# A change to a kernel

A Trainium2 kernel in Tile for eight cores. Each change is traced through the code before it is run; then its result is given, and at the end why.

## The inputs

From the reference program:

~~~python
D_MODEL = 1024
BATCH = 1
SEQ = 1024
DEPTH = 2
CHUNK = 64
N_MIXERS = 2
EPS = 1e-6
GDN_QK_HEADS = 8
GDN_V_HEADS = 16
GDN_HEAD_DIM = 128
GDN_QK_WIDTH = GDN_QK_HEADS * GDN_HEAD_DIM
GDN_V_WIDTH = GDN_V_HEADS * GDN_HEAD_DIM
GDN_CONV_CH = 2 * GDN_QK_WIDTH + GDN_V_WIDTH
GDN_IN_WIDTH = GDN_CONV_CH + GDN_V_WIDTH + 2 * GDN_V_HEADS
CONV_WIDTH = 4
FOX_HEADS = 16
FOX_HEAD_DIM = 64
FOX_WIDTH = FOX_HEADS * FOX_HEAD_DIM
FOX_IN_WIDTH = 4 * FOX_WIDTH + FOX_HEADS
Q_BLOCK = 128
N_LAYERS_A = (DEPTH + 1) // 2
N_LAYERS_B = DEPTH // 2
kernel_name = "hybrid_gdn_fox_adaln_trunk"
_drawn_inputs = setup_float32
def setup_float32(seed: int = 0) -> dict:
    key = jax.random.key(0)
    ks = jax.random.split(key, 20)
    nrm = jax.random.normal
    D = D_MODEL
    dt = jnp.exp(jax.random.uniform(ks[7], (N_LAYERS_A, GDN_V_HEADS),
                                    minval=np.log(1e-3), maxval=np.log(1e-1)))
    return {
        "x": nrm(ks[0], (BATCH, SEQ, D), jnp.float32),
        "c": nrm(ks[1], (BATCH, D), jnp.float32),
        "norm_w": 1.0 + 0.1 * nrm(ks[2], (DEPTH, D), jnp.float32),
        "ada_w": 0.5 * D ** -0.5 * nrm(ks[3], (DEPTH, D, 3 * D), jnp.float32),
        "ada_b": 0.02 * nrm(ks[4], (DEPTH, 3 * D), jnp.float32),
        "a_w_in": D ** -0.5 * nrm(ks[5], (N_LAYERS_A, D, GDN_IN_WIDTH), jnp.float32),
        "a_conv_w": CONV_WIDTH ** -0.5 * nrm(ks[6], (N_LAYERS_A, CONV_WIDTH, GDN_CONV_CH), jnp.float32),
        "a_A_log": jnp.log(jax.random.uniform(ks[8], (N_LAYERS_A, GDN_V_HEADS), minval=1.0, maxval=16.0)),
        "a_dt_bias": dt + jnp.log(-jnp.expm1(-dt)),
        "a_norm_w": 1.0 + 0.1 * nrm(ks[9], (N_LAYERS_A, GDN_HEAD_DIM), jnp.float32),
        "a_w_out": GDN_V_WIDTH ** -0.5 * nrm(ks[10], (N_LAYERS_A, GDN_V_WIDTH, D), jnp.float32),
        "b_w_in": D ** -0.5 * nrm(ks[11], (N_LAYERS_B, D, FOX_IN_WIDTH), jnp.float32),
        "b_f_bias": jax.random.uniform(ks[12], (N_LAYERS_B, FOX_HEADS), minval=1.0, maxval=5.0),
        "b_qn_w": 1.0 + 0.1 * nrm(ks[13], (N_LAYERS_B, FOX_HEAD_DIM), jnp.float32),
        "b_kn_w": 1.0 + 0.1 * nrm(ks[14], (N_LAYERS_B, FOX_HEAD_DIM), jnp.float32),
        "b_w_out": FOX_WIDTH ** -0.5 * nrm(ks[15], (N_LAYERS_B, FOX_WIDTH, D), jnp.float32),
        "final_norm_w": 1.0 + 0.1 * nrm(ks[16], (D,), jnp.float32),
    }
def setup_float32(seed=0):
    import zlib
    import numpy as np
    out = dict(_drawn_inputs(seed))
    spreads = {}
    factors = {'ada_b': 3.057, 'b_qn_w': 8.0, 'b_kn_w': 8.0}
    for name, (base, spread) in spreads.items():
        noise = np.random.default_rng([zlib.crc32(name.encode()), seed]).standard_normal(out[name].shape)
        drawn = base * np.exp(spread * noise) if base else spread * noise
        out[name] = __import__('jax').numpy.asarray(drawn.astype(out[name].dtype))
    for name, factor in factors.items():
        out[name] = (out[name] * factor).astype(out[name].dtype)
    return out
def setup_inputs():
    return {k: jnp.asarray(v).astype(jnp.bfloat16) for k, v in setup_float32(0).items()}
~~~

## The kernel

This version passes the check below. Parts that the changes do not touch are left out, as marked.

~~~python
import numpy as np
import ml_dtypes
import concourse.bass as bass
import concourse.tile as tile
from concourse import mybir
from concourse.replica_groups import get_dma_mask_from_physical, logical_to_physical_core_id
from concourse.libnrt import CoreAddress
BF = mybir.dt.bfloat16
F32 = mybir.dt.float32
A = mybir.ActivationFunctionType
O = mybir.AluOpType
AX = mybir.AxisListType
GROUPS = [list(range(8))]
EPS = 1e-6
NEG = -1e30
SHARD = ("core_a", "core_b", "hbm")
LNEXP = "natural_log_exp_and_others"
SILU = "silu_and_others"
def input_shard_spec():
    return {
        "ada_w": (None, None, SHARD),
        "ada_b": (None, SHARD),
        "a_A_log": (None, SHARD),
        "a_dt_bias": (None, SHARD),
    }
# ... lines 26 to 41 left out
def kernel(tc, ins, outs):
    nc = tc.nc
    V, S, G, T = nc.vector, nc.scalar, nc.gpsimd, nc.tensor
    out = outs[0]
    nosync = mybir.DependencyInfo(mybir.DependencyClass.NoSync, mybir.DependencyReason.DATA)
    def after(a, b):
        tc.add_manual_dep(a.ins, b.ins.name, nosync, reason="order")
# ... lines 49 to 53 left out
    with tc.sbuf_pool(name="main", bufs=1) as pool, tc.sbuf_pool(name="work", bufs=2) as wk, tc.psum_pool(name="psum", bufs=6) as pp:
        cur_pool = [pool]
        def sb(shape, dt, name, tag=None):
            return cur_pool[0].tile(shape, dt, name=name, tag=tag or name)
        def mb(shape, dt, name, tag=None):
            return pool.tile(shape, dt, name=name, tag=tag or name)
        pa_cm = tc.sbuf_pool(name="pa", bufs=1)
        pa = pa_cm.__enter__()
        def sa(shape, dt, name, tag=None):
            return pa.tile(shape, dt, name=name, tag=tag or name)
        def ps(dt=F32):
            t = pp.tile([128, 512] if dt is F32 else [128, 1024], dt, tag="ps", name="ps")
            return t
        def pl():
            return pp.tile([128, 512], F32, tag="pl", name="pl", bufs=2)
        def w(shape, dt, tag):
            return wk.tile(shape, dt, tag=tag, name=tag)
# ... lines 71 to 91 left out
        Q = nc.sync
        cwd = ins["a_conv_w"][0]
        gpid = nc.gpsimd.partition_id()
        G.dma_start(out=vrow[25:29, :], in_=cwd[:, bass.ds(gpid * 128 + 1024, 128)])
        G.dma_start(out=vrow[29:33, :], in_=cwd[:, bass.ds(gpid * 128, 128)])
# ... lines 97 to 106 left out
        def rstd_from(dst, src_ps, scale, eps):
            tv = dst
            S.activation(tv, src_ps, A.Ln, bias=epst[:, {EPS: 0, EPS * EPS * 128: 1}[eps]:][:, 0:1], scale=scale)
            S.activation(dst, tv, A.Exp, scale=-0.5)
        def normT(xt, xtb_sq, dst_rs, tagp):
            p_ = ps()
            for k in range(8):
                T.matmul(p_[:, 0:128], ones, xtb_sq[:, k, :], start=(k == 0), stop=(k == 7))
            rstd_from(dst_rs, p_[:, 0:128], 1.0 / 1024, EPS)
# ... lines 116 to 136 left out
        NR = 41
        modl, scl = [], []
        def mods_mm(i):
            pm = ps()
            for j in range(3):
                for k in range(8):
                    T.matmul(pm[:, j:j + 1], ada[:, i, k, j * 128:j * 128 + 128], cond[:, k:k + 1], start=(k == 0), stop=(k == 7))
            modp = sb([128, 3], F32, f"modp{i}")
            V.tensor_tensor(out=modp[:], in0=pm[:, 0:3], in1=vec[:, 16 + 3 * i:19 + 3 * i], op=O.add)
            return modp
        def mods_ex(i, modp):
            modg = sb([128, 8, 3], F32, f"modg{i}")
            with tc.collective(replica_groups=GROUPS, shared_outs=[modg[:]], sems=1, stream=f"m{i}") as cc:
                (r_,) = cc.sems
                n_ = cc.remote_dma_broadcast_einops(modg[:], modp[:], remote_sem=r_, repeat="R p f -> S p R f")
                cc.wait_inc(r_, n_, acquire=[modg[:]])
            ml = sb([128, 24], F32, f"modl{i}")
            V.tensor_copy(ml[:].rearrange("p (r j) -> p r j", j=3), modg[:])
            sc_ = sb([128, 8], F32, f"scl{i}")
            V.scalar_tensor_tensor(out=sc_[:], in0=ml[:, 8:16], scalar=1.0, in1=vec[:, 8 * i:8 * i + 8], op0=O.add, op1=O.mult)
            modl.append(ml)
            scl.append(sc_)
        def warm(n):
            p_ = ps()
            for i in range(n):
                T.matmul(p_[:].rearrange("p (i c) -> p i c", i=4), ident, ones.unsqueeze(1).to_broadcast([128, 4, 128]), start=True, stop=True)
        P = [None] * 4
# ... lines 164 to 169 left out
        def sq(r, on_dve=False):
            junk = w([128, 1024], BF, "rsw")
            if on_dve:
                V.tensor_tensor_reduce(out=junk[:], in0=xr[:, r], in1=xr[:, r], scale=1.0, scalar=0.0, op0=O.mult, op1=O.add, accum_out=ssx[:, 0, r:r + 1])
            else:
                S.activation(junk[:], xr[:, r], A.Square, accum_out=ssx[:, 0, r:r + 1])
        def rs(r2):
            s2 = slice(2 * r2, 2 * r2 + 2)
            S.activation(ssx[:, 1, s2], ssx[:, 0, s2], A.Ln, scale=1.0 / 1024, bias=epst[:, 0:1])
            S.activation(ssx[:, 2, s2], ssx[:, 1, s2], A.Exp, scale=-0.5)
        def dg_(r2):
            for r in (2 * r2, 2 * r2 + 1):
                V.tensor_scalar(out=dgr[:, r], in0=ident, scalar1=ssx[:, 2, r:r + 1], scalar2=None, op0=O.mult)
        def rs_T(r2):
            p_ = ps()
            s2 = slice(2 * r2, 2 * r2 + 2)
            T.matmul(p_[:, 0:256], ones, dgr[:, s2].rearrange("p r t -> p (r t)"), start=True, stop=True)
            S.copy(rsb[:, s2].rearrange("p r t -> p (r t)"), p_[:, 0:256])
        def x_T(r):
            pt = ps(BF)
            for k in range(8):
                T.transpose(pt[:, k * 128:k * 128 + 128], xr[:, r, k * 128:k * 128 + 128], ident)
            return pt
        def x_N(r, pt):
            V.tensor_tensor(out=xgv[:, r], in0=pt[:].rearrange("p (k t) -> p k t", k=8), in1=rsb[:, r].unsqueeze(1).to_broadcast([128, 8, 128]), op=O.mult)
        shb = sb([128, 2, 8], BF, "shb")
        bvec = sb([128, 6], F32, "bvec")
        def bias_mm(blk, col):
            p_ = ps()
            for k in range(8):
                T.matmul(p_[:, 0:2], wA[:, k, col:col + 128], shb[:, :, k], start=(k == 0), stop=(k == 7))
            V.tensor_reduce(out=bvec[:, blk:blk + 1], in_=p_[:, 0:2], axis=AX.X, op=O.add)
        def w_scale(E_, col, n):
            v = wA[:, :, col:col + n]
            E_.tensor_tensor(out=v, in0=v, in1=scl[0][:].unsqueeze(2).to_broadcast([128, 8, n]), op=O.mult)
        acc = {}
        def proj_r(blk, col, r, ev=True):
            if r % 4 == 0:
                acc[blk] = pl()
            for k in range(8):
                T.matmul(acc[blk][:, (r % 4) * 128:(r % 4) * 128 + 128], wA[:, k, col:col + 128], xgv[:, r, k, :], start=(r % 4 == 0 and k == 0), stop=(k == 7), skip_group_check=True)
            if r == 3 and ev:
                acc_ev(blk)
            if r == 7 and ev:
                acc_ev7(blk)
        def acc_ev7(blk):
            V.tensor_scalar(out=P[blk][:, 515:1027], in0=acc[blk][:], scalar1=bvec[:, blk:blk + 1], scalar2=None, op0=O.add)
        def acc_ev(blk):
            S.activation(P[blk][:, 3:515], acc[blk][:], A.Identity, bias=bvec[:, blk:blk + 1])
# ... lines 219 to 299 left out
        p_ = ps()
        for k in range(8):
            for part in range(2):
                T.matmul(p_[:, 0:4], shb[:, part, k:k + 1].to_broadcast([128, 128]), wA[:, k, 768:772], start=(k == 0 and part == 0), stop=(k == 7 and part == 1))
        V.tensor_copy(bab[:], p_[:, 0:4])
        V.tensor_tensor(out=bab[:, 2:4], in0=bab[:, 2:4], in1=dtb[:], op=O.add)
        w_scale(V, 768, 4)
        pba = ps()
        def ba_r(n):
            for k in range(8):
                T.matmul(pba[:, n * 4:n * 4 + 4], xgv[:, n, k, :], wA[:, k, 768:772], start=(k == 0), stop=(k == 7))
# ... lines 311 to 321 left out
        def diags(a, b):
            for i in range(a, b):
                V.tensor_scalar(out=diag[:, i], in0=ident, scalar1=vec[:, 25 + i:26 + i], scalar2=None, op0=O.mult)
# ... lines 325 to 333 left out
        def proj_mm(p_, col, hf, ks):
            for k in ks:
                T.matmul(p_[:].rearrange("p (r t) -> p r t", r=4), wA[:, k, col:col + 128], xgv[:, hf * 4:hf * 4 + 4, k, :], start=(k == 0), stop=(k == 7))
# ... lines 337 to 361 left out
        def conv_mm(blk, hf, p_=None):
            p_ = p_ or ps()
            for tau in range(4):
                T.matmul(p_[:], diag[:, (1 - blk) * 4 + tau], P[blk][:, tau + hf * 512:tau + hf * 512 + 512], start=(tau == 0), stop=(tau == 3))
            return p_
        def conv_act(blk, hf, p_):
            S.activation(skd[blk][:, hf * 512:hf * 512 + 512], p_[:], A.Silu)
# ... lines 369 to 393 left out
        def decay_mm(j):
            p_ = ps()
            for i in range(4):
                ix = j * 4 + i
                for part in range(2):
                    T.matmul(p_[:, i * 128:i * 128 + 128], lgs[:, part, ix:ix + 1].to_broadcast([128, 128]), ub, start=(i == 0 and part == 0), stop=False, skip_group_check=True)
            pR[j] = p_
        def decay_E(j):
            S.activation(Eb[:, j * 4:j * 4 + 4, :].rearrange("p i c -> p (i c)"), pR[j][:], A.Exp)
        def mask_mm(j):
            T.matmul(pR[j][:].rearrange("p (i c) -> p i c", i=4), ident, mneg_kq.unsqueeze(1).to_broadcast([128, 4, 128]), start=False, stop=True, skip_group_check=True)
# ... lines 405 to 429 left out
        def kkT(j):
            pG = pl()
            for i in range(4):
                sl = slice((j * 4 + i) * 128, (j * 4 + i) * 128 + 128)
                T.matmul(pG[:, i * 128:i * 128 + 128], sk1[:, sl], sk1[:, sl], start=True, stop=True)
            pGs.append(pG)
# ... lines 436 to 445 left out
        def zfill(n=1):
            for _ in range(n):
                if zfills:
                    zfills.pop(0)()
        fst = {}
        def f_proj(key, col, hf, part, done):
            def go():
                if part == 0:
                    fst[key, hf] = pl() if key[0] == "z" else ps()
                p_ = fst[key, hf]
                proj_mm(p_, col, hf, range(part * 4, part * 4 + 4))
                if part == 1:
                    done(p_)
            return go
        def f_vconv(n2):
            def go():
                p_ = ps()
                for i in range(4):
                    n, h = n2 * 2 + i // 2, i % 2
                    for tau in range(4):
                        T.matmul(p_[:, i * 128:i * 128 + 128], P[2 + h][:, n * 128 + tau:n * 128 + tau + 128], diag[:, 8 + h * 4 + tau], start=(tau == 0), stop=(tau == 3))
                S.activation(uwr[:, n2 * 4:n2 * 4 + 4, 0:128], p_[:].rearrange("p (i c) -> p i c", i=4), A.Silu)
                us = uwr[:, n2 * 4:n2 * 4 + 4, 0:128].rearrange("p (n h) c -> p n h c", h=2)
                G.tensor_tensor(out=us, in0=us, in1=rk[:, 3, n2 * 2:n2 * 2 + 2].unsqueeze(2).unsqueeze(3).to_broadcast([128, 2, 2, 128]), op=O.mult)
            return go
        def f_ktok():
            pt = ps(BF)
            for n in range(8):
                T.transpose(pt[:, n * 128:n * 128 + 128], sk1[:, n * 128:n * 128 + 128], ident)
            S.copy(ktok[:].rearrange("p n d -> p (n d)"), pt[:])
            for j in range(2):
                kb_ = ktok[:, j * 4:j * 4 + 4].unsqueeze(2).to_broadcast([128, 4, 2, 128])
                for dst, sc_ in ((uwr[:, j * 8:j * 8 + 8, 128:256], eg), (kdat[:, j * 8:j * 8 + 8, 0:128], ekd)):
                    G.tensor_tensor(out=dst.rearrange("p (n h) c -> p n h c", h=2), in0=kb_,
                                    in1=sc_[:, j * 8:j * 8 + 8].rearrange("p (n h) -> p n h", h=2).unsqueeze(3).to_broadcast([128, 4, 2, 128]), op=O.mult)
        def f_qk(j):
            def go():
                pQ = ps()
                for i in range(4):
                    sl = slice((j * 4 + i) * 128, (j * 4 + i) * 128 + 128)
                    T.matmul(pQ[:, i * 128:i * 128 + 128], sk1[:, sl], sk0[:, sl], start=True, stop=True)
                qks = w([128, 512], BF, "qks")
                S.activation(qks[:], pQ[:], A.Copy, scale=-1.0)
                G.tensor_tensor(out=kdat[:, j * 8:j * 8 + 8, 128:256].rearrange("p (n h) c -> p n h c", h=2),
                                in0=qks[:].rearrange("p (n c) -> p n c", n=4).unsqueeze(2).to_broadcast([128, 4, 2, 128]),
                                in1=dec[:, j * 8:j * 8 + 8, :].rearrange("p (n h) c -> p n h c", h=2), op=O.mult)
            return go
        def f_xT():
            pt = ps(BF)
            for k in range(8):
                T.transpose(pt[:, k * 128:k * 128 + 128], xrow[:, k * 128:k * 128 + 128], ident)
            S.copy(xT[:].rearrange("p k t -> p (k t)"), pt[:])
        xT = sb([128, 8, 128], BF, "xT")
        def p_done(blk, hf):
            return lambda p_: S.activation(P[blk][:, 3 + hf * 512:515 + hf * 512], p_[:], A.Identity, bias=bvec[:, blk:blk + 1])
        def z_done(h, hf):
            return lambda p_: S.activation(zT[:, h, hf * 512:hf * 512 + 512], p_[:], A.Silu, bias=bvec[:, 4 + h:5 + h])
        for hf in range(2):
            for h in range(2):
# ... lines 505 to 511 left out
        for h in range(2):
            for hf in range(2):
                for part in range(2):
                    zfills.append(f_proj(("z", h), 512 + h * 128, hf, part, z_done(h, hf)))
        fills.insert(5, lambda: mods_ex(1, mods_mm(1)))
        fills.insert(6, f_xT)
        def fill(n=1):
            for _ in range(n):
                if fills:
                    fills.pop(0)()
# ... lines 522 to 531 left out
        S.activation(rk[:, 3], rk[:, 2], A.Exp, scale=0.5)
        fill(2)
        kkT(1)
        proj_r(0, 0, 4)
        proj_r(0, 0, 5)
        BT = sa([128, 16, 128], BF, "BT")
        Z = sa([128, 16, 128], BF, "Z", "Z")
        X = sa([128, 16, 128], BF, "X")
# ... lines 540 to 548 left out
        def tr_X(j):
            pt = ps(BF)
            for i in range(8):
                T.transpose(pt[:, i * 128:i * 128 + 128], Z[:, j * 8 + i], ident)
            S.copy(X[:, j * 8:j * 8 + 8].rearrange("p i c -> p (i c)"), pt[:])
        def f_conv(hf):
            def go():
                if hf == 0:
                    S.preload_act_table_set(SILU)
                conv_act(0, hf, conv_mm(0, hf))
            return go
# ... lines 560 to 564 left out
        S.activation(P[0][:, 515:1027], acc[0][:], A.Identity, bias=bvec[:, 0:1])
        fill(1)
        tr_X(1)
        for li, b in enumerate((2, 4, 8, 16, 32, 64)):
# ... lines 569 to 573 left out
            def hv(t, js, s):
                return t[:, js].rearrange("p i (k two b) -> p i k two b", two=2, b=b)[:, :, :, s, :]
            def pv4(p_):
                return p_[:].rearrange("p (i k b) -> p i k b", i=8, b=b)
            for j in range(2):
# ... lines 579 to 584 left out
                if j == 1 or li == 0:
                    fill(1 + (li in (1, 2, 5)))
            for j in range(2):
                js = slice(j * 8, j * 8 + 8)
                if li < 5:
# ... lines 590 to 592 left out
                    for i in range(8):
                        ix = j * 8 + i
                        T.matmul(p2[:, i * 64:i * 64 + 64].rearrange("p (k b) -> p k b", b=b), Z[:, ix], Yl[:, ix].rearrange("p (k two b) -> p k two b", two=2, b=b)[:, :, 0, :], start=(j == 0 and i == 0), stop=(i == 7), skip_group_check=True)
                    if j:
                        S.copy(hv(X, js, 0), pv4(p2))
# ... lines 598 to 603 left out
                V.tensor_tensor(out=hv(Z, js, 1), in0=hv(Z, js, 1), in1=pv4(p3), op=O.add)
                if j == 1 and li < 5:
                    fill(1 + (li == 3))
                if j == 0 and li >= 4:
                    zfill()
            if li == 2:
# ... lines 610 to 617 left out
        MQ = uwr
        def do_uw(j):
            p_ = ps()
            for i in range(2):
                ix = j * 2 + i
                T.matmul(p_[:, i * 256:i * 256 + 256], Z[:, ix], uwr[:, ix], start=True, stop=True)
            dst = uw[:, j * 2:j * 2 + 2].rearrange("p i f -> p (i f)")
            if j % 2 == 0:
                V.tensor_copy(dst, p_[:])
            else:
                S.copy(dst, p_[:])
        def do_mq(j):
            p2 = ps()
            for i in range(2):
                ix = j * 2 + i
                T.matmul(p2[:, i * 256:i * 256 + 256], uw[:, ix, 128:256], kdat[:, ix], start=True, stop=True)
            pv_ = p2[:].rearrange("p (i f) -> p i f", i=2)
            jx = slice(j * 2, j * 2 + 2)
            S.copy(MQ[:, jx, 0:128], pv_[:, :, 0:128])
            V.tensor_tensor(out=MQ[:, jx, 128:256], in0=pv_[:, :, 128:256], in1=qd[:, jx], op=O.add)
        do_uw(0)
        do_uw(1)
        fill(99)
        zfill()
        dg = sa([128, 8, 128], BF, "dg", "P2")
# ... lines 643 to 645 left out
        def gate_b(hf):
            p_ = ps()
            T.matmul(p_[:], ones, dg[:, hf * 4:hf * 4 + 4].rearrange("p k c -> p (k c)"), start=True, stop=True)
            V.tensor_copy(gb[:, hf * 512:hf * 512 + 512], p_[:])
# ... lines 650 to 660 left out
        def step(n):
            for h in range(2):
                ix = n * 2 + h
                p_ = ps()
                T.matmul(p_[:, 0:128], kdat[:, ix, 0:128], uw[:, ix, 0:128], start=True, stop=(n == 0))
                if n > 0:
                    T.matmul(p_[:, 0:128], MQ[:, ix, 0:128], St[:, ix], start=False, stop=True)
                    V.scalar_tensor_tensor(out=St[:, ix + 2], in0=St[:, ix], scalar=egl[:, ix:ix + 1], in1=p_[:, 0:128], op0=O.mult, op1=O.add)
                else:
                    V.tensor_copy(St[:, ix + 2], p_[:, 0:128])
        tzo = sa([128, 4, 512], BF, "tzo", "X")
        def do_o(n4, h):
            p_ = ps() if n4 else pl()
            for i in range(4):
                n = n4 * 4 + i
                ix = n * 2 + h
                o_ = p_[:, i * 128:i * 128 + 128]
                T.matmul(o_, uw[:, ix, 0:128], kdat[:, ix, 128:256], start=True, stop=(n == 0))
                if n > 0:
                    T.matmul(o_, St[:, ix], MQ[:, ix, 128:256], start=False, stop=True)
            sq_ = w([128, 512], BF, "sqo")
            S.activation(sq_[:], p_[:], A.Square)
            return p_, sq_
        def gate_o(n4, h, st):
            V.scalar_tensor_tensor(out=tzo[:, n4 * 2 + h], in0=st[0][:], scalar=anw[:, 0:1], in1=zT[:, h, n4 * 512:n4 * 512 + 512], op0=O.mult, op1=O.mult)
        def fin_o(n4, sts):
            pns = []
            for h in range(2):
                pn = ps()
                T.matmul(pn[:], ones, sqqe[:, n4 * 512:n4 * 512 + 512], start=True, stop=False)
                T.matmul(pn[:], ones, sts[h][1][:], start=False, stop=True)
                pns.append(pn)
            for h in range(2):
                S.activation(rso[:, n4 * 2 + h], pns[h][:], A.Ln, bias=epst[:, 1:2], scale=1.0 / 128)
                if n4:
                    exp_o(n4, (h,))
        def exp_o(n4, hs=range(2)):
            for h in hs:
                S.activation(rsb_o[:, n4 * 2 + h], rso[:, n4 * 2 + h], A.Exp, scale=-0.5)
        def out_o(n4, h):
            V.tensor_tensor(out=og[:, n4 * 4:n4 * 4 + 4, h, :], in0=tzo[:, n4 * 2 + h].rearrange("p (n c) -> p n c", n=4),
                            in1=rsb_o[:, n4 * 2 + h].rearrange("p (n c) -> p n c", n=4), op=O.mult)
# ... lines 703 to 741 left out
        ENG = mybir.EngineType
        ms3 = tc.manual_schedule(engines={ENG.PE, ENG.Activation, ENG.DVE})
        ms3.__enter__()
        qa, ka, vo, nmz = [], [], [], []
        for h in range(2):
            qa.append(sb([128, 1024], BF, f"qa{h}"))
            ka.append(sb([128, 1024], BF, f"ka{h}"))
            vo.append(sb([128, 8, 128], BF, f"vo{h}"))
            nmz.append(sb([128, 8, 65], BF, f"nmz{h}"))
# ... lines 751 to 753 left out
        for h in range(2):
            G.memset(qa[h][64:128, :], 0.0)
            G.memset(ka[h][64:128, :], 0.0)
            G.memset(qa[h][64:68, :], 1.0)
            G.memset(qa[h][64:65, :], 0.0)
            G.memset(nmz[h][:], 0.0)
            G.memset(vo[h][:], 1.0)
        warm(15)
        def scale_wo2(k):
            V.tensor_tensor(out=wo2[:, k], in0=wo2[:, k], in1=gb[:], op=O.mult)
# ... lines 764 to 769 left out
        def o_mm(d4, i, h):
            for r in range(8):
                T.matmul(pds[i][:, d4 * 128:d4 * 128 + 128], wo[:, 2 * r + h, d4 * 512 + i * 128:d4 * 512 + i * 128 + 128], oR[h][:, r], start=(h == 0 and d4 == 0 and r == 0), stop=(h == 1 and r == 7), skip_group_check=True)
        for d4 in range(2):
            for i in range(4):
# ... lines 775 to 780 left out
                V.scalar_tensor_tensor(out=x1[:, d], in0=p_, scalar=modl[0][:, 16 + d:17 + d], in1=xT[:, d], op0=O.mult, op1=O.add)
                S.activation(sq1[:, d], x1[:, d], A.Square)
                if d > 1:
                    T.matmul(pn1[:, 0:128], ones, sq1[:, d - 2], start=(d == 2), stop=False)
        T.matmul(pn1[:, 0:128], ones, sq1[:, 6], start=False, stop=False)
        warm(2)
        T.matmul(pn1[:, 0:128], ones, sq1[:, 7], start=False, stop=True)
        warm(6)
        wBz = mb([128, 8, 1024], BF, "wBz", "wo")
        nc.sync.dma_start(out=wBz[:], in_=ins["b_w_in"][0, :, 3072:4096].rearrange("(k p) n -> p k n", p=128))
        rs1 = sb([128, 128], F32, "rs1")
        rstd_from(rs1[:], pn1[:, 0:128], 1.0 / 1024, EPS)
        h2n = sb([128, 8, 128], BF, "h2n")
        h2 = sb([128, 8, 128], BF, "h2")
        qkw = sb([128, 1], F32, "qkw")
        V.scalar_tensor_tensor(out=qkw[:], in0=vec[:, 23:24], scalar=0.125, in1=vec[:, 24:25], op0=O.mult, op1=O.mult)
        for k in range(8):
            V.scalar_tensor_tensor(out=h2n[:, k], in0=x1[:, k], scalar=scl[1][:, k:k + 1], in1=rs1[:], op0=O.mult, op1=O.mult)
            S.activation(h2[:, k], h2n[:, k], A.Identity, bias=modl[1][:, k:k + 1])
        x1h = sb([128, 8, 128], BF, "x1h")
        G.tensor_copy(x1h[:], x1[:])
        def a2a(dst, src, stream):
            with tc.collective(replica_groups=GROUPS, shared_outs=[dst], sems=1, stream=stream) as cc:
                (r_,) = cc.sems
                n_ = cc.remote_dma_broadcast_einops(dst, src, remote_sem=r_, rearrange="R p S f -> S p R f")
                cc.wait_inc(r_, n_, acquire=[dst])
        sQK = [sb([128, 8, 128], BF, "sQ"), sb([128, 8, 128], BF, "sK")]
        sV = sb([128, 8, 128], BF, "sV")
        sF = sb([128, 8, 4], BF, "sF")
        rQK = [sb([128, 8, 128], BF, "rQ"), sb([128, 8, 128], BF, "rK")]
        rV = sb([128, 8, 128], BF, "rV")
        rF = sb([128, 8, 4], BF, "rF")
        def qk_mm(p_, qi, pr, k, first):
            i = pr % 4
            T.matmul(p_[:, i * 128:i * 128 + 128], wB[:, k, qi * 1024 + pr * 128:qi * 1024 + pr * 128 + 128], h2[:, k], start=first, stop=(k == 7), skip_group_check=True)
        def qk_n1(p_, act=False):
            sq_ = w([128, 512], BF, "sqo")
            if act:
                S.activation(sq_[:], p_[:], A.Square)
            else:
                cp = w([128, 512], BF, "ot")
                V.tensor_copy(cp[:], p_[:])
                V.tensor_tensor(out=sq_[:], in0=cp[:], in1=cp[:], op=O.mult)
            return sq_
        def qk_n2(qi, g4, sq_, split=False):
            pn = ps()
            T.matmul(pn[:], bones, sq_[:], start=True, stop=True)
            rs = pb.tile([128, 512], F32, tag=f"rsq{g4}", name="rsq")
            if split:
                S.activation(rs[:], pn[:], A.Ln, bias=epst[:, 0:1], scale=1.0)
                return rs
            rstd_from(rs[:], pn[:], 1.0, EPS)
            return rs
        def qk_n3(qi, g4, p_, rs):
            dst = sQK[qi][:, g4 * 4:g4 * 4 + 4, :]
            pv_ = p_[:].rearrange("p (s t) -> p s t", s=4)
            rv = rs[:].rearrange("p (s t) -> p s t", s=4)
            if qi == 0:
                V.scalar_tensor_tensor(out=dst, in0=pv_, scalar=qkw[:, 0:1], in1=rv, op0=O.mult, op1=O.mult)
            else:
                V.tensor_tensor(out=dst, in0=pv_, in1=rv, op=O.mult)
        pq = [ps(), ps()]
        for k in range(8):
            for pr in range(8):
                qk_mm(pq[pr // 4], 0, pr, k, k == 0 and pr % 4 == 0)
        pf = ps()
        for k in range(8):
            T.matmul(pf[:, 0:16], h2[:, k], wB[:, k, 3072:3088], start=(k == 0), stop=(k == 7))
        fin = sb([128, 16], F32, "fin")
        V.tensor_tensor(out=fin[:], in0=pf[:, 0:16], in1=fb[:], op=O.add)
        fab = sb([128, 16], F32, "fab")
        V.scalar_tensor_tensor(out=fab[:], in0=fin[:], scalar=-1.0, in1=fin[:], op0=O.mult, op1=O.min)
        sqa = qk_n1(pq[0], True)
        sqb = qk_n1(pq[1], True)
        S.activation(fab[:], fab[:], A.Exp)
        S.activation(fab[:], fab[:], A.Ln, bias=1.0)
        sBf = sb([128, 16], F32, "sBf")
        V.scalar_tensor_tensor(out=sBf[:], in0=fin[:], scalar=0.0, in1=fab[:], op0=O.min, op1=O.subtract)
        sBfv = sBf[:].rearrange("p (s h) -> p s h", h=2)
        V.tensor_copy(sF[:, :, 0:2], sBfv)
        V.tensor_tensor(out=sF[:, :, 2:4], in0=sBfv, in1=sF[:, :, 0:2], op=O.subtract)
        a2a(rF[:], sF[:], "f")
        pk = [ps(), ps()]
        def k_mm(prs):
            for pr in prs:
                for k in range(8):
                    qk_mm(pk[pr // 4], 1, pr, k, k == 0 and pr % 4 == 0)
        k_mm((0, 1))
        na = qk_n2(0, 0, sqa)
        nb = qk_n2(0, 1, sqb)
        k_mm((2, 3))
        sqk0 = qk_n1(pk[0])
        qk_n3(0, 0, pq[0], na)
        qk_n3(0, 1, pq[1], nb)
        a2a(rQK[0][:], sQK[0][:], "q")
        k_mm((4, 5, 6))
        nc_ = qk_n2(1, 0, sqk0, True)
        pc = ps()
        for part in range(2):
            T.matmul(pc[:, 0:16].rearrange("p (n h) -> p n h", h=2), ub, rF[:, :, 2 * part:2 * part + 2], start=(part == 0), stop=False, skip_group_check=True)
        for n in range(7):
            for part in range(2):
                T.matmul(pc[:, 2 * n + 2:16].rearrange("p (n h) -> p n h", h=2), ones, rF[:, n, 2 * part:2 * part + 2].unsqueeze(1).to_broadcast([128, 7 - n, 2]), start=False, stop=(n == 6 and part == 1), skip_group_check=True)
        ncum = sb([128, 2, 8, 1], F32, "ncum")
        cur = sb([128, 2, 8, 1], F32, "cur")
        V.tensor_scalar(out=ncum[:].rearrange("p h n o -> p n (h o)"), in0=pc[:, 0:16].rearrange("p (n h) -> p n h", h=2), scalar1=-1.0, scalar2=None, op0=O.mult)
        src = ncum
        for part in range(3):
            V.tensor_copy(cs[:, :, :, 65 + part:66 + part], src[:])
            if part < 2:
                V.tensor_tensor(out=cur[:], in0=src[:], in1=cs[:, :, :, 65 + part:66 + part], op=O.subtract)
                src = cur
        k_mm((7,))
        sqk1 = qk_n1(pk[1], True)
        S.activation(nc_[:], nc_[:], A.Exp, scale=-0.5)
        qk_n3(1, 0, pk[0], nc_)
        pvv = [ps(), ps()]
        def v_mm(hf, ks):
            for k in ks:
                T.matmul(pvv[hf][:], h2[:, k], wB[:, k, 2048 + hf * 512:2560 + hf * 512], start=(k == 0), stop=(k == 7))
        v_mm(0, range(3))
        nd = qk_n2(1, 1, sqk1)
        qk_n3(1, 1, pk[1], nd)
        a2a(rQK[1][:], sQK[1][:], "k")
        v_mm(0, range(3, 8))
        S.copy(sV[:, 0:4], pvv[0][:].rearrange("p (s f) -> p s f", s=4))
        def cum_T(h):
            for g4 in range(2):
                p_ = ps()
                for i in range(4):
                    T.matmul(p_[0:68, i * 128:i * 128 + 128], cs[:, h, g4 * 4 + i, :], ident, start=True, stop=True)
                S.copy(ka[h][64:68, g4 * 512:g4 * 512 + 512], p_[64:68, :])
        cum_T(0)
        v_mm(1, range(7))
        cum_T(1)
        zB = sb([128, 8, 128], BF, "zB")
        zp = {}
        def z_mm(g4, prs=range(4)):
            if 0 in prs:
                zp[g4] = ps()
            p_ = zp[g4]
            for i in prs:
                pr = g4 * 4 + i
                for k in range(8):
                    T.matmul(p_[:, i * 128:i * 128 + 128], wBz[:, k, pr * 128:pr * 128 + 128], h2[:, k], start=(k == 0), stop=(k == 7))
            if 3 not in prs:
                return
            zd = zB[:, g4 * 4:g4 * 4 + 4].rearrange("p s t -> p (s t)")
            if g4:
                S.activation(zd, p_[:], A.Silu)
            else:
                V.tensor_copy(zd, p_[:])
        def load_qk(h):
            hs = slice(h * 64, h * 64 + 64)
            E_ = G if h else V
            E_.tensor_copy(qa[h][0:64, :].rearrange("p (r t) -> p r t", r=8), rQK[0][hs, :, :])
            V.tensor_copy(ka[h][0:64, :].rearrange("p (r t) -> p r t", r=8), rQK[1][hs, :, :])
        mx = {}
        def sp_piece(h, qb, g):
            def go():
                W = (qb + 1) * 128
                wd = min(512, W - g * 512)
                p_ = ps()
                lastg = (g + 1) * 512 >= W
                T.matmul(p_[:, 0:wd], qa[h][:, qb * 128:qb * 128 + 128], ka[h][:, g * 512:g * 512 + wd], start=True, stop=not lastg)
                if lastg:
                    T.matmul(p_[:, wd - 128:wd], ident, mneg_qk, start=False, stop=True)
                if qb < 4:
                    V.tensor_reduce(out=nmz[h][:, qb, 64:65], in_=p_[:, 0:wd], axis=AX.X, op=O.max, negate=True)
                else:
                    V.tensor_reduce(out=mx[h][:, qb - 4, g:g + 1], in_=p_[:, 0:wd], axis=AX.X, op=O.max)
                    if qb == 7 and g == 1:
                        V.tensor_reduce(out=nmz[h][:, 4:8, 64:65].rearrange("p a o -> p (a o)"), in_=mx[h][:], axis=AX.X, op=O.max, negate=True)
            return go
        def sp(h, qg):
            if qg == 1:
                mx[h] = sb([128, 4, 2], F32, f"mx{h}")
            return [sp_piece(h, qb, g) for qb in range(qg * 4, qg * 4 + 4) for g in range(qg + 1)]
        def sp_fin(h, qg, eng=None):
            p_ = ps()
            for i in range(4):
                T.matmul(p_[0:65, i * 128:i * 128 + 128], nmz[h][:, qg * 4 + i, :], ident, start=True, stop=True)
            if eng is V:
                V.tensor_copy(qa[h][64:65, qg * 512:qg * 512 + 512], p_[64:65, :])
            else:
                S.copy(qa[h][64:65, qg * 512:qg * 512 + 512], p_[64:65, :])
        oB = sb([128, 8, 128], BF, "oB")
        units = [(0, 0), (0, 1), (1, 1), (1, 0)]
        po = {}
        poh = {}
        rsh = {}
        lag = []
        def st_step(u, kb):
            h, qg = u
            if kb == 0:
                po[u] = pl()
            q0 = max(kb * 128, qg * 512)
            N = qg * 512 + 512 - q0
            p_ = ps()
            dgl = kb * 128 >= qg * 512
            T.matmul(p_[:, 0:N], ka[h][:, kb * 128:kb * 128 + 128], qa[h][:, q0:q0 + N], start=True, stop=not dgl)
            if dgl:
                T.matmul(p_[:, 0:128], ident, mneg_kq, start=False, stop=True)
            pT = pb.tile([128, 512], BF, tag=f"pT{st_step.n % 5}", name="pT")
            st_step.n += 1
            S.activation(pT[:, 0:N], p_[:, 0:N], A.Exp)
            lag.append((u, kb, pT, N))
        st_step.n = 0
        def pv_step():
            u, kb, pT, N = lag.pop(0)
            h, qg = u
            nk = 4 * qg + 4
            if u == (1, 1):
                if kb == 0:
                    poh[1] = ps()
                    poh[0] = po[u]
                hs = slice(h * 64, h * 64 + 64)
                os_ = slice(64 - h * 64, 128 - h * 64)
                for i0 in (0, 1):
                    ke = nk - 3 + 2 * i0
                    if kb > ke:
                        continue
                    c0, c1 = max(512 - N, i0 * 256), i0 * 256 + 256
                    T.matmul(poh[i0][:, c0 - i0 * 256:256], vo[h][:, kb], pT[:, c0 - 512 + N:c1 - 512 + N], start=(kb == 0), stop=(kb == ke))
                    if kb == ke:
                        rsh[i0] = w([128, 512], F32, "rsw")[:, 0:256]
                        S.activation(rsh[i0][hs, :], poh[i0][os_, 0:256], A.Ln)
                if kb == nk - 1:
                    for i0 in (0, 1):
                        lt = rsh[i0]
                        S.activation(lt[hs, :], lt[hs, :], A.Exp, scale=-1.0)
                        q_ = qg * 4 + 2 * i0
                        V.tensor_tensor(out=oB[hs, q_:q_ + 2, :], in0=poh[i0][hs, 0:256].rearrange("p (s t) -> p s t", s=2), in1=lt[hs, :].rearrange("p (s t) -> p s t", s=2), op=O.mult)
                return
            T.matmul(po[u][:, 512 - N:512], vo[h][:, kb], pT[:, 0:N], start=(kb == 0), stop=(kb == nk - 1))
            if kb == nk - 1:
                hs = slice(h * 64, h * 64 + 64)
                os_ = slice(64 - h * 64, 128 - h * 64)
                lt = w([128, 512], F32, "rsw")
                if u == (0, 1):
                    V.reciprocal(lt[hs, :], po[u][os_, :])
                else:
                    S.activation(lt[hs, :], po[u][os_, :], A.Ln)
                    S.activation(lt[hs, :], lt[hs, :], A.Exp, scale=-1.0)
                norms.append(lambda: V.tensor_tensor(out=oB[hs, qg * 4:qg * 4 + 4, :], in0=po[u][hs, :].rearrange("p (s t) -> p s t", s=4), in1=lt[hs, :].rearrange("p (s t) -> p s t", s=4), op=O.mult))
        norms = []
        def norm():
            norms.pop(0)()
        def attn(u, kbs, fillers=()):
            fillers = list(fillers)
            for kb in kbs:
                st_step(u, kb)
                if fillers:
                    fillers.pop(0)()
                if len(lag) > 2:
                    pv_step()
            for f in fillers:
                f()
        def run(l):
            for f in l:
                f()
        load_qk(0)
        load_qk(1)
        b_, c_, d_ = sp(0, 1), sp(1, 1), sp(1, 0)
        run(sp(0, 0))
        v_mm(1, range(7, 8))
        S.copy(sV[:, 4:8], pvv[1][:].rearrange("p (s f) -> p s f", s=4))
        a2a(rV[:], sV[:], "v")
        for h in range(2):
            G.tensor_copy(vo[h][:, :, h * 64:h * 64 + 64], rV[:, :, h * 64:h * 64 + 64])
        run(d_)
        sp_fin(0, 0)
        run(b_[:3])
        attn((0, 0), range(4), [lambda: sp_fin(1, 0), b_[3], b_[4]])
        attn((1, 0), range(4), b_[5:])
        norm()
        run(c_[:2])
        sp_fin(0, 1)
        run(c_[2:5])
        attn((0, 1), range(3), c_[5:])
        norm()
        attn((0, 1), range(3, 6))
        sp_fin(1, 1, V)
        attn((0, 1), range(6, 8))
        attn((1, 1), range(2))
        attn((1, 1), range(2, 5), [lambda: z_mm(0, (0,)), lambda: z_mm(0, (1,))])
        norm()
        attn((1, 1), range(5, 8))
        while lag:
            pv_step()
            if norms:
                norm()
        z_mm(0, (2, 3))
        S.preload_act_table_set(SILU)
        S.activation(zB[:, 0:4], zB[:, 0:4], A.Silu)
        oB2 = sb([128, 8, 128], BF, "oB2")
        a2a(oB2[:], oB[:], "p")
        og2 = sb([128, 8, 128], BF, "og2")
        pys = [ps(), ps(), ps()]
        cols = [(0, 512), (512, 768), (768, 1024)]
        for y_, (c0, c1) in zip(pys, cols):
            for i in range((c1 - c0) // 128):
                d = c0 // 128 + i
                T.matmul(y_[:, i * 128:i * 128 + 128], x1h[:, d], ident, start=(i == 0), stop=False, skip_group_check=True)
        z_mm(1)
        def gate2(k2):
            V.tensor_tensor(out=og2[:, 2 * k2:2 * k2 + 2], in0=oB2[:, 2 * k2:2 * k2 + 2], in1=zB[:, 2 * k2:2 * k2 + 2], op=O.mult)
        def o_mm(i, ks):
            c0, c1 = cols[i]
            for k in ks:
                T.matmul(pys[i][:, 0:c1 - c0], og2[:, k], wo2[:, k, c0:c1], start=False, stop=(k == 7), skip_group_check=True)
        S.preload_act_table_set(LNEXP)
        for k2 in range(4):
            gate2(k2)
        ss = sb([128, 3], F32, "ss")
        for ks in (range(4), range(4, 8)):
            for i in range(3):
                o_mm(i, ks)
        for i, (y_, (c0, c1)) in enumerate(zip(pys, cols)):
            j_ = w([128, 512], BF, "sqo")
            S.activation(j_[:, 0:c1 - c0], y_[:, 0:c1 - c0], A.Square, accum_out=ss[:, i:i + 1])
        rf = sb([128, 3], F32, "rf")
        yw = sb([128, 1024], F32, "yw")
        fo = sb([128, 1024], BF, "fo")
        for i, (y_, (c0, c1)) in enumerate(zip(pys, cols)):
            if i == 1:
                V.tensor_tensor(out=rf[:, 0:1], in0=ss[:, 0:1], in1=ss[:, 1:2], op=O.add)
                V.tensor_scalar(out=rf[:, 0:1], in0=rf[:, 0:1], scalar1=1.0 / 1024, scalar2=EPS, op0=O.mult, op1=O.add)
            V.tensor_tensor(out=yw[:, c0:c1], in0=y_[:, 0:c1 - c0], in1=fw[:, c0:c1], op=O.mult)
        S.activation(rf[:, 1:2], ss[:, 2:3], A.Ln, scale=1.0 / 1024, bias=rf[:, 0:1])
        S.activation(rf[:, 2:3], rf[:, 1:2], A.Exp, scale=-0.5)
        for i in range(4):
            cl = slice(i * 256, i * 256 + 256)
            if i % 2:
                S.activation(fo[:, cl], yw[:, cl], A.Copy, scale=rf[:, 2:3])
            else:
                V.tensor_scalar(out=fo[:, cl], in0=yw[:, cl], scalar1=rf[:, 2:3], scalar2=None, op0=O.mult)
        ms3.__exit__(None, None, None)
        fr = mb([128, 4, 8, 256], BF, "fr", "wo")
        dsto = out[0].rearrange("(r p) f -> p r f", p=128)
        def route(arm, r):
            base = arm.logical - arm.logical % 8
            src_ = logical_to_physical_core_id(base + r, arm.node_id_4)
            dst_ = logical_to_physical_core_id(base, arm.node_id_4)
            return CoreAddress.from_physical(dst_), get_dma_mask_from_physical(src_, dst_)
        groups = (range(1, 4), range(4, 8))
        with tc.collective(replica_groups=GROUPS, shared_outs=[fr[:]], sems=8, stream="g") as cc:
            for arm in tc.SwitchCoreId([ENG.Pool, ENG.SP, ENG.Activation], n=128):
                rank = arm.logical % 8
                if rank:
                    to, mask = route(arm, rank)
                    for hf in range(4):
                        cl = slice(hf * 256, hf * 256 + 256)
                        cc.remote_dma(fr[:, hf, rank], fo[:, cl], remote_sem=cc.sems[2 * hf + rank // 4], pid=to.pnc, routing_id=to.rid, dma_engine_mask=mask)
                else:
                    nc.sync.dma_start(out=dsto[:, 0], in_=fo[:])
                    cc.wait_entry_barrier(synchronizes=[fr[:]])
                    for hf in range(4):
                        for g_, rs_ in enumerate(groups):
                            a_, b_ = rs_[0], rs_[-1] + 1
                            n_ = sum(route(arm, r)[1].bit_count() for r in rs_)
                            cc.wait_inc(cc.sems[2 * hf + g_], n_, acquire=[fr[:, hf, a_:b_]])
                            (nc.scalar, nc.sync)[g_].dma_start(out=dsto[:, a_:b_, hf * 256:hf * 256 + 256], in_=fr[:, hf, a_:b_])
        pb_cm.__exit__(None, None, None)
~~~

## The check

Each version is built for the chip and then run in the instruction-level simulator with its race detector on. The run must end, and the outputs must be finite and agree with the reference within bounds. A version can fail by a data race, a semaphore race, a deadlock, NaN or inf, wrong values, a read of memory that it has not written, or a refusal by the build. The simulator fills memory that was never written with NaN and refuses most reads of bytes that still belong to an earlier tile. Tile gives a tile its slot at its first write; tiles of one tag take their slots in the order in which the code first writes them, while other ready work may be reordered; a deadlock over slots is found when the kernel is built.

## Change 1, to the kernel above

~~~diff
--- before.py
+++ after.py
@@ -978,12 +978,15 @@
             N = qg * 512 + 512 - q0
             p_ = ps()
             dgl = kb * 128 >= qg * 512
-            T.matmul(p_[:, 0:N], ka[h][:, kb * 128:kb * 128 + 128], qa[h][:, q0:q0 + N], start=True, stop=not dgl)
-            if dgl:
+            pre = u == (1, 1) and kb >= 6
+            T.matmul(p_[:, 0:N], ka[h][:, kb * 128:kb * 128 + 128], qa[h][:, q0:q0 + N], start=True, stop=not pre)
+            if pre:
                 T.matmul(p_[:, 0:128], ident, mneg_kq, start=False, stop=True)
             pT = pb.tile([128, 512], BF, tag=f"pT{st_step.n % 5}", name="pT")
             st_step.n += 1
             S.activation(pT[:, 0:N], p_[:, 0:N], A.Exp)
+            if dgl and not pre:
+                G.affine_select(out=pT[:, 0:128], in_=pT[:, 0:128], compare_op=O.is_ge, fill=0.0, base=0, pattern=[[1, 128]], channel_multiplier=-1)
             lag.append((u, kb, pT, N))
         st_step.n = 0
         def pv_step():
~~~

### Trace

1. The hunks, all inside `st_step`.
   - First matmul: `stop=not dgl` becomes `stop=not pre`, with `pre = u == (1, 1) and kb >= 6`. It touches one "ps" bank, columns 0:N.
   - Mask matmul with `mneg_kq`: now only for kb 6 and 7 of unit (1, 1).
   - New `G.affine_select` in place on `pT[:, 0:128]`, bf16 in SBUF, tag pT0 to pT4, after the Exp and before `lag.append`.

2. Accumulation group. Unit (0, 0), kb 0: dgl is true and pre false, so one matmul runs with start=True, stop=True, N=512. Unit (0, 1), kb 3: dgl false, same flags as before. Unit (1, 1), kb 7: dgl is `896 >= 512`, pre true, so start, then the mask with stop=True, N=128. For unit (1, 1), `pre` implies `dgl`, so no mask lands on an off-diagonal block. Every group starts and stops.

3. Does the select keep the right triangle? The stationary operand is `ka[h][:, kb * 128:kb * 128 + 128]`, so partition p is key kb*128+p. With dgl, `q0 = max(kb * 128, qg * 512)` equals kb*128, so column j is query kb*128+j. The value is 0 + j - p, kept if >= 0, which is key <= query. At p=0, j=0 it keeps; p=127, j=0 it fills 0.0; p=127, j=127 it keeps. Causal, diagonal included. The geometry is right at kb 0, and at kb 5 of unit (1, 1), where N=384 and only the first 128 columns are the diagonal block.

4. Operands and order. The Trainium skill's PSUM page bars GpSimd from PSUM; `pT` is in SBUF, so that rule is met. The Exp writes 0:N before the select reads 0:128, and `pv_step` reads `pT[:, 0:N]` later. All three go through the tracked tile, so waits come from the dependency tracker: Activation, then Pool, then PE. `ms3` names PE, Activation and DVE only. Those waits do not depend on Pool being in that set.

5. Could Pool close a cycle? The earlier Pool work here is the `vo[h]` copies, which wait for `rV`. The a2a of `sV` is issued before the attn calls, and its sources come from `pvv`, none of which waits on a pT. The select for kb 0 waits only on its Exp. `if len(lag) > 2: pv_step()` keeps at most three entries after each trip, against five pT tags; slot 0 returns at the sixth step, when its PV matmul was issued long before. No cycle shows.

6. What does the Exp now read? Formerly the future keys got `mneg_kq` (NEG = -1e30, definition of the tile left out) before the Exp, giving 0. Now it reads raw scores minus the row maximum. That maximum is taken in `sp_piece`, where `T.matmul(p_[:, wd - 128:wd], ident, mneg_qk, ...)` masks the future keys. So it bounds the allowed keys only. Can a future key exceed it by more than fp32 exp can hold, about 88.7?

7. Magnitude. `setup_float32` multiplies `b_qn_w` and `b_kn_w` by 8.0. `qkw` is their product times 0.125, about 64*0.125 = 8 per channel. With `bones` giving a per-head mean square (its fill is left out), normalised q and k have unit RMS over 64 channels, so their dot product has spread near 8. Scores then spread by about 64.
   Query 0 of block 0 has one allowed key; its maximum is that key's own score. The other 127 keys differ from it by a spread of about 90, so many differences exceed 88.7, and the largest is likely above 150. The `ncum` term adds more for future keys, since it is the negated cumulative log-sigmoid and grows with the key index.
   Early rows of the first diagonal block, on both heads, therefore overflow in `S.activation(pT[:, 0:N], p_[:, 0:N], A.Exp)`. bf16 has the same range, so the stored value is inf.

8. Does the select cure it? It replaces, by predicate, with fill 0.0, so no inf*0 product is formed if it is a true select, and PV would then see finite values. The final outputs could therefore be right. But the check names NaN or inf as a failure on its own, and the infinity is written into `pT` by the Exp before the select runs. In the passing code the maximum covers every unmasked entry, so the same Exp stayed at or below about 1.

9. Remaining places. Blocks kb 6 and 7 of (1, 1) keep the mask. Later diagonal blocks have hundreds of allowed keys behind their maximum and overflow less often, though the first block, unit (0, 0), kb 0, is met first.

10. Weighing. Triangle, ordering, slots and operand memory all hold. The fault expected is data-driven: inf from the Exp over unmasked future keys at the first `st_step` of (0, 0), independent of schedule. The forecast is a non-finite value on the way; the remaining doubt is whether an infinity that the select overwrites is counted, in which case the version would pass.

Verdict before the run: it produces NaN or inf (chance of passing: 30 in 100).

### Result

The version produced NaN or inf.

~~~text
concourse.bass_interp.WorkerFailure: Worker process crashed during simulation: 1 (exit code 1), 2 (exit code 1), 3 (exit code 1), 4 (exit code 1), 5 (exit code 1), 6 (exit code 1), 7 (exit code 1), 8 (exit code 1)
Worker 1 raised bass_rust.NonfiniteError: dt.float32@ps_2264_set:[[512, 128], [1, 512]]_acted has 31 nonfinite elements, 0.04730224609375%
(The other workers' errors are in this exception's `raised`, and on stderr.)
~~~

## Trying a fix

Steps 6 to 8 found it. The 31 nonfinite elements of Worker 1's `_acted` array are 0.0473% of 128 x 512, which fits unit (0, 0), kb 0, N=512. The repair must bound the diagonal scores before the Exp, since the select comes afterwards.

~~~diff
--- before.py
+++ after.py
@@ -983,4 +983,6 @@
             if pre:
                 T.matmul(p_[:, 0:128], ident, mneg_kq, start=False, stop=True)
+            elif dgl:
+                V.tensor_scalar(out=p_[:, 0:128], in0=p_[:, 0:128], scalar1=60.0, scalar2=None, op0=O.min)
             pT = pb.tile([128, 512], BF, tag=f"pT{st_step.n % 5}", name="pT")
             st_step.n += 1
~~~

The clamp gives the Exp at most 60 on every diagonal block without the mask, about 1e26, finite in fp32 and bf16; the select then zeroes future keys. Allowed scores lie near or below 0, even with a bf16-rounded maximum, so they keep their values. The fp32 write in PSUM follows a closed group, and the new Vector instruction waits only on its matmul, so no cycle appears. The remaining doubt is the select itself or a second hidden fault. Chance of passing: 86 in 100.

The patched version passed the check.

The run confirms that bounding the diagonal scores before the Exp closes the fault (not run on a chip). The patch cures it: `min` with 60.0 keeps the Exp finite, and Pool still masks afterwards. It gives up a direct path from matmul to Exp: 14 diagonal steps gain a Vector instruction. That allowed scores lie near or below 0 is argued, not measured. It leaves future keys finite but unmasked at the Exp, so the right outputs still rest on the select.

## Why change 1 failed

The rule is the check's: NaN or inf in an activation's result fails a version, even where a later instruction would overwrite it. Before the change the `mneg_kq` matmul ran ahead of the Exp on every diagonal block, so future keys came in at about -1e30 and left as 0. No such check stops a chip. If the select replaces by predicate there, it overwrites those entries with 0.0 before the PV matmul reads them, and the outputs would be right even without the clamp (not run). What the clamp removes is the infinity on the way.

The trace in hindsight. The forecast was right. Steps 6 to 8 decided it.

Step 5 is false in "The earlier Pool work here is the `vo[h]` copies": `load_qk(1)` also puts the `qa[1]` copy on Pool through `E_ = G if h else V`. Its "at most three entries after each trip" is loose: three is the peak before `pv_step`, and at most two remain after it. Step 9 is false in "Later diagonal blocks have hundreds of allowed keys": the first query of block 1 has 129.

Step 7's "likely above 150" is an estimate, and its "on both heads" is not shown by the message, which names one tile. The fills of `mneg_qk`, `mneg_kq` and `bones` are left out. The result settles step 10's doubt: an infinity due to be overwritten still counts. Step 10's (0, 0) stays likely, since kb 0 of (1, 0) and kb 4 of (0, 1) and (1, 1) also have N = 512. The patched version clamps all of these blocks, so its run does not tell them apart.

To carry over. When a causal mask moves from before Exp to a select after it, check whether the subtracted maximum still bounds every entry Exp reads; a maximum over allowed keys does not bound the future ones, and this check counts an infinity in Exp's result even if it is overwritten later.
